# A change to a kernel

A Trainium2 kernel in Tile for eight cores. Each change is traced through the code before it is run; then its result is given, and at the end why.

## The inputs

From the reference program:

~~~python
D_MODEL = 1024
BATCH = 1
SEQ = 1024
DEPTH = 1
ATTN_WIDTH = D_MODEL // 2
ATTN_HEAD_DIM = 64
ATTN_QK_DIM = ATTN_HEAD_DIM // 2
ATTN_HEADS = ATTN_WIDTH // ATTN_HEAD_DIM
POOL_WIDTH = D_MODEL // 4
POOL_WINDOWS = (2, 4, 8, 16)
POOL_GROUPS = len(POOL_WINDOWS)
POOL_GROUP_DIM = POOL_WIDTH // POOL_GROUPS
CONV_WIDTH = D_MODEL // 4
CONV_GROUPS = 4
CONV_K = 3
MIX_WIDTH = ATTN_WIDTH + POOL_WIDTH + CONV_WIDTH
IN_WIDTH = 3 * ATTN_WIDTH + POOL_WIDTH + 3 * CONV_WIDTH
D_FF = ((8 * D_MODEL // 3 + 255) // 256) * 256
Q_BLOCK = 128
EPS = 1e-6
kernel_name = "hymba_style_diffattn_pool_shortconv_encoder"
_drawn_inputs = setup_float32
def setup_float32(seed: int = 0) -> dict:
    key = jax.random.key(0)
    ks = jax.random.split(key, 20)
    f32 = jnp.float32
    n = lambda k, shape, s: jax.random.normal(k, shape, f32) * s
    return {
        "x": n(ks[0], (BATCH, SEQ, D_MODEL), 1.0),
        "c": n(ks[1], (BATCH, D_MODEL), 1.0),
        "w_ada": n(ks[2], (DEPTH, D_MODEL, 6 * D_MODEL), D_MODEL ** -0.5),
        "b_ada": n(ks[3], (DEPTH, 6 * D_MODEL), 0.02),
        "g_mix": 1.0 + n(ks[4], (DEPTH, D_MODEL), 0.1),
        "w_in": n(ks[5], (DEPTH, D_MODEL, IN_WIDTH), D_MODEL ** -0.5),
        "lambda_q1": n(ks[6], (DEPTH, ATTN_QK_DIM), 0.1),
        "lambda_k1": n(ks[7], (DEPTH, ATTN_QK_DIM), 0.1),
        "lambda_q2": n(ks[8], (DEPTH, ATTN_QK_DIM), 0.1),
        "lambda_k2": n(ks[9], (DEPTH, ATTN_QK_DIM), 0.1),
        "g_subln": 1.0 + n(ks[10], (DEPTH, ATTN_WIDTH), 0.1),
        "w_pool": n(ks[11], (DEPTH, POOL_GROUPS, POOL_GROUP_DIM, POOL_GROUP_DIM), POOL_GROUP_DIM ** -0.5),
        "pool_scale": 1.0 + n(ks[12], (DEPTH, POOL_WIDTH), 0.1),
        "conv_w": n(ks[13], (DEPTH, CONV_K, CONV_WIDTH), 0.5),
        "w_out": n(ks[14], (DEPTH, MIX_WIDTH, D_MODEL), MIX_WIDTH ** -0.5),
        "g_ffn": 1.0 + n(ks[15], (DEPTH, D_MODEL), 0.1),
        "w_gate_up": n(ks[16], (DEPTH, D_MODEL, 2 * D_FF), D_MODEL ** -0.5),
        "w_down": n(ks[17], (DEPTH, D_FF, D_MODEL), D_FF ** -0.5),
        "g_final": 1.0 + n(ks[18], (D_MODEL,), 0.1),
    }
def setup_float32(seed=0):
    import zlib
    import numpy as np
    out = dict(_drawn_inputs(seed))
    spreads = {}
    factors = {'lambda_q1': 8.0, 'lambda_k1': 8.0, 'lambda_q2': 6.15, 'lambda_k2': 8.0}
    for name, (base, spread) in spreads.items():
        noise = np.random.default_rng([zlib.crc32(name.encode()), seed]).standard_normal(out[name].shape)
        drawn = base * np.exp(spread * noise) if base else spread * noise
        out[name] = __import__('jax').numpy.asarray(drawn.astype(out[name].dtype))
    for name, factor in factors.items():
        out[name] = (out[name] * factor).astype(out[name].dtype)
    return out
def setup_inputs():
    return {k: jnp.asarray(v).astype(jnp.bfloat16) for k, v in setup_float32(0).items()}
~~~

## The kernel

This version passes the check below. Parts that the changes do not touch are left out, as marked.

~~~python
import contextlib
import numpy as np
import ml_dtypes
from concourse import bass, mybir
from concourse.libnrt import PhysicalAddress, logical_to_physical_core_id
from concourse.replica_groups import get_dma_mask_from_physical
BF = mybir.dt.bfloat16
F32 = mybir.dt.float32
AF = mybir.ActivationFunctionType
ALU = mybir.AluOpType
AX = mybir.AxisListType
ds = bass.ds
EPS = 1e-6
LAMBDA_INIT = 0.2
QSCALE = 32 ** -0.5
GROUPS = [list(range(8))]
A8 = ("core_a", "core_b", "hbm")
def input_shard_spec():
    return {
        "x": (None, A8, None),
        "c": (None, A8),
        "w_ada": (None, A8, None),
        "g_subln": (None, A8),
    }
# ... lines 25 to 29 left out
    aug = np.zeros((8, 5, 4, 1024))
# ... lines 31 to 50 left out
        aug=aug.astype(bf), ct=ct.astype(bf),
        ident=np.eye(128).astype(bf), edge=edge.astype(np.float32),
    )
def kernel(tc, ins, outs):
    with contextlib.ExitStack() as es:
        _body(tc, ins, outs, es)
def _body(tc, ins, outs, es):
    nc = tc.nc
    T = {k: nc.inline_tensor(v, name="tab_" + k) for k, v in _tables().items()}
# ... lines 60 to 62 left out
    PE, ACT, DVE, POOL, SP = nc.tensor, nc.scalar, nc.vector, nc.gpsimd, nc.sync
    SYNC = mybir.DependencyInfo(mybir.DependencyClass.Sync, mybir.DependencyReason.DATA)
# ... lines 65 to 71 left out
    attn = contextlib.ExitStack()
    at_ = attn.enter_context(tc.sbuf_pool(name="at_", bufs=1, side="right"))
    es.enter_context(tc.manual_schedule())
    ACT.preload_act_table_set("natural_log_exp_and_others")
    wz = per.tile([128, 512], BF, name="wz")
    DVE.memset(wz[:], 0.0)
    xo = per.tile([128, 1024], BF, name="xo")
    SP.dma_start(out=xo[:], in_=x)
    crow = per.tile([1, 128], BF, name="crow")
    SP.dma_start(out=crow[:], in_=ins["c"][:, :])
    ident = per.tile([128, 128], BF, name="ident")
    SP.dma_start(out=ident[:], in_=T["ident"][:, :])
    wa = ea.tile([128, 48, 128], BF, name="wa")
    adav = w_ada.rearrange("p (m c) -> p m c", c=128)
    SP.dma_start(out=wa[:, 0:16, :], in_=adav[:, 0:16, :])
    pid = SP.partition_id()
    pid_g = POOL.partition_id()
    G = ea.tile([128, 2, 10, 512], BF, name="G")
    Gv = G[:].rearrange("p a r (j c) -> p a r j c", c=128)
    for a in range(2):
        POOL.memset(Gv[:, a, 0, :, 120:128], 0.0)
        POOL.memset(Gv[:, a, 9, :, 0:8], 0.0)
    sm = per.tile([72, 128], BF, name="sm")
    for (o, n, src) in ((0, 48, ins["b_ada"][0]), (48, 8, ins["g_mix"][0]), (56, 8, ins["g_ffn"][0]),
                        (64, 6, ins["conv_w"][0].rearrange("k c -> (k c)")), (70, 2, ins["pool_scale"][0])):
        POOL.dma_start(out=sm[o:o + n, :], in_=src.rearrange("(a p) -> a p", p=128))
    wbd = mid.tile([128, 2, 128], BF, name="wbd")
    POOL.memset(wbd[:], 0.0)
    QK = at_.tile([128, 4, 1024], BF, name="QK")
    DVE.memset(QK[:].rearrange("p a b -> p (a b)").bitcast(F32), 0.0)
    wr = ea.tile([128, 8, 192], BF, name="wr")
    for s in range(3):
        SP.dma_start(out=wr[:, :, s * 64:(s + 1) * 64],
                     in_=w_in[:, ds(pid * 64 + s * 512, 64)].rearrange("(j p) c -> p j c", p=128))
    for p in range(2):
        SP.dma_start(out=QK[64 + 32 * p:69 + 32 * p, p:p + 3], in_=T["aug"][ds(pid, 1), :, p:p + 3, :].rearrange("o a b c -> (o a) b c"))
    CT = at_.tile([128, 128], BF, name="CT")
    SP.dma_start(out=CT[:], in_=T["ct"][ds(pid, 1)].rearrange("o a c -> (o a) c"))
    lv = per.tile([128, 4, 32], BF, name="lv")
    for i, nm in enumerate(("lambda_q1", "lambda_k1", "lambda_q2", "lambda_k2")):
        SP.dma_start(out=lv[:, i, :], in_=ins[nm][0].partition_broadcast(128))
    gb = per.tile([128, 64], BF, name="gb")
    SP.dma_start(out=gb[:], in_=ins["g_subln"][0].partition_broadcast(128))
    edge = mid.tile([128, 258], F32, name="edge")
    SP.dma_start(out=edge[:], in_=T["edge"][ds(pid, 1)].rearrange("o a b -> (o a) b"))
    for g in range(4):
        b = 64 * (g % 2)
        SP.dma_start(out=wbd[b:b + 64, g // 2, b:b + 64], in_=ins["w_pool"][0, g])
    bulk, issued = [], []
    wpc = wpo.tile([128, 8, 1024], BF, name="wpc", offset=0)
    wo = wpo.tile([128, 8, 1024], BF, name="wo", offset=16384)
    NT = [(i * 512, 512) for i in range(5)] + [(2560, 256)]
    NF = len(NT)
    gsrc = w_gu.rearrange("(j p) c -> p j c", p=128)
    wg, wd = {}, {}
    for h in range(2):
        bulk.append(lambda h=h: SP.dma_start(out=wa[:, 16 + 16 * h:32 + 16 * h, :], in_=adav[:, 16 + 16 * h:32 + 16 * h, :]))
    for h in range(2):
        bulk.append(lambda h=h: SP.dma_start(out=wpc[:, 4 * h:4 * h + 4, :], in_=w_in[512 * h:512 * h + 512, 1536:2560].rearrange("(j p) c -> p j c", p=128)))
    for h in range(2):
        bulk.append(lambda h=h: SP.dma_start(out=wo[:, 4 * h:4 * h + 4, :], in_=w_out[512 * h:512 * h + 512, :].rearrange("(j p) c -> p j c", p=128)))
    def q_gu(pool, i):
        def go(b, h):
            o, n = NT[i]
            if i not in wg:
                wg[i] = pool().tile([128, 2, 8, n], BF, name=f"wg{i}")
            return SP.dma_start(out=wg[i][:, b, 4 * h:4 * h + 4], in_=gsrc[:, 4 * h:4 * h + 4, 2816 * b + o:2816 * b + o + n])
        for b in range(2):
            for h in range(2):
                bulk.append(lambda b=b, h=h: go(b, h))
    def q_dn(i):
        def go(h):
            o, n = NT[i]
            nj = n // 128
            if i not in wd:
                wd[i] = (pools["late1"].tile([128, nj, 1024], BF, name=f"wd{i}") if i < 4 else
                         wpo.tile([128, nj, 1024], BF, name=f"wd{i}", offset=20480 + 8192 * (i - 4)))
            s = slice(h * nj // 2, (h + 1) * nj // 2)
            return SP.dma_start(out=wd[i][:, s], in_=w_dn[o + s.start * 128:o + s.stop * 128, :].rearrange("(j p) c -> p j c", p=128))
        for h in range(2):
            bulk.append(lambda h=h: go(h))
# ... lines 153 to 158 left out
    gfb = per.tile([128, 1024], BF, name="gfb")
    bulk.append(lambda: SP.dma_start(out=gfb[:], in_=ins["g_final"][:].partition_broadcast(128)))
    def pump(n, after=None):
        for _ in range(min(n, len(bulk))):
            d = bulk.pop(0)()
            if len(issued) >= 3:
                tc.add_manual_dep(d.ins, issued[-3].ins.name, SYNC, reason="pace")
            if after is not None:
                tc.add_manual_dep(d.ins, after.ins.name, SYNC, reason="gate")
                after = None
            issued.append(d)
    eps = per.tile([128, 1], F32, name="eps")
    DVE.memset(eps[:], EPS)
    one11 = per.tile([1, 1], BF, name="one11")
    DVE.memset(one11[:], 1.0)
    vaug = at_.tile([128, 8, 2, 65], BF, name="vaug")
    DVE.memset(vaug[:, :, :, 64:65], 1.0)
    def rsqrt(dst, ss, n, tag, bias=eps):
        ln = wk.tile([128, dst.shape[1]], F32, name="ln", tag="ln" + tag)
        ACT.activation(out=ln[:], in_=ss, func=AF.Ln, bias=bias[:], scale=1.0 / n)
        return ACT.activation(out=dst, in_=ln[:], func=AF.Exp, scale=-0.5)
    xoT = per.tile([128, 8, 128], BF, name="xoT")
    madA = ea.tile([128, 8, 16], F32, name="madA")
    madB = per.tile([128, 8, 32], F32, name="madB")
    mpA = per.tile([128, 16], F32, name="mpA")
    mpB = per.tile([128, 32], F32, name="mpB")
    smT = per.tile([128, 72], F32, name="smT")
    modsA = per.tile([128, 16], F32, name="modsA")
    modsB = per.tile([128, 32], F32, name="modsB")
    A1 = per.tile([128, 8], F32, name="A1")
    A2 = per.tile([128, 8], F32, name="A2")
    sh1b = per.tile([128, 8], BF, name="sh1b")
    ps = es.enter_context(tc.psum_pool(name="ps", bufs=1))
    BK = 2048
    pst = ps.tile([128, 512], F32, name="pst", offset=0)
    tp = [ps.tile([128, 4, 128], BF, name=f"tp{a}", offset=(1 + a) * BK) for a in range(2)]
    smp = ps.tile([128, 72], BF, name="smp", offset=3 * BK)
    pq = [ps.tile([128, 512], F32, name=f"pq{h}", offset=(4 + h) * BK) for h in range(2)]
    pvb = ps.tile([128, 64], F32, name="pvb", offset=3 * BK)
    pv = ps.tile([128, 8, 64], F32, name="pv", offset=7 * BK)
    def warm(pt, n):
        for _ in range(n):
            PE.matmul(pt[:], lhsT=wz[:, 0:128], rhs=wz[:], start=True, stop=True)
    dmy = ps.tile([128, 512], F32, name="dmy", offset=6 * BK)
    warm(dmy, 5)
    PE.matmul(pst[:, 0:1], lhsT=crow[:], rhs=one11[:], start=True, stop=True)
    warm(dmy, 2)
    ce = per.tile([128, 1], F32, name="ce")
    cact = per.tile([128, 1], BF, name="cact")
    ss = per.tile([128, 2], F32, name="ss")
    sst = per.tile([128, 1], F32, name="sst")
    rs = per.tile([128, 1], F32, name="rs")
    junk = wk.tile([128, 1024], BF, name="junk", bufs=1)
    xs = wk.tile([128, 1024], BF, name="xs", bufs=1)
    ACT.activation(out=junk[:, 0:512], in_=xo[:, 0:512], func=AF.Square, accum_out=ss[:, 0:1])
    DVE.scalar_tensor_tensor(out=junk[:, 512:1024], in0=xo[:, 512:1024], scalar=1.0, in1=xo[:, 512:1024],
                             op0=ALU.mult, op1=ALU.mult, accum_out=ss[:, 1:2])
    DVE.tensor_tensor(out=sst[:], in0=ss[:, 0:1], in1=ss[:, 1:2], op=ALU.add)
    rsqrt(rs[:], sst[:], 1024, "x")
    ACT.activation(out=ce[:], in_=pst[:, 0:1], func=AF.Exp, scale=-1.0)
    for h in range(2):
        DVE.tensor_scalar(out=xs[:, h * 512:(h + 1) * 512], in0=xo[:, h * 512:(h + 1) * 512], scalar1=rs[:], scalar2=None, op0=ALU.mult)
    DVE.tensor_scalar(out=ce[:], in0=ce[:], scalar1=1.0, scalar2=None, op0=ALU.add)
    DVE.reciprocal(out=ce[:], in_=ce[:])
    DVE.tensor_tensor(out=cact[:], in0=pst[:, 0:1], in1=ce[:], op=ALU.mult)
    for j in range(8):
        PE.transpose(out=tp[j // 4][:, j % 4, :], in_=xs[:, j * 128:(j + 1) * 128], identity=ident[:])
    for m in range(16):
        PE.matmul(pst[:, 16 + m:17 + m], lhsT=wa[:, m, :], rhs=cact[:], start=True, stop=True)
    warm(dmy, 2)
    PE.transpose(out=smp[:], in_=sm[:], identity=ident[0:72, 0:72])
    warm(dmy, 3)
    DVE.tensor_copy(out=xoT[:, 0:4, :], in_=tp[0][:])
    ACT.copy(out=xoT[:, 4:8, :], in_=tp[1][:])
    DVE.tensor_copy(out=mpA[:], in_=pst[:, 16:32])
    ACT.copy(out=smT[:], in_=smp[:])
# ... lines 235 to 245 left out
    DVE.tensor_reduce(out=modsA[:], in_=madA[:].rearrange("p r m -> p m r"), axis=AX.X, op=ALU.add)
    DVE.tensor_tensor(out=modsA[:], in0=modsA[:], in1=smT[:, 0:16], op=ALU.add)
    DVE.scalar_tensor_tensor(out=A1[:], in0=modsA[:, 8:16], scalar=1.0, in1=smT[:, 48:56], op0=ALU.add, op1=ALU.mult)
    gate = DVE.tensor_copy(out=sh1b[:], in_=modsA[:, 0:8])
    pump(7, after=gate)
    ws = ea.tile([128, 8, 192], BF, name="ws")
# ... lines 252 to 261 left out
    qkb = per.tile([128, 1], F32, name="qkb")
    qkbs = per.tile([128, 1], F32, name="qkbs")
    vb = per.tile([128, 64], F32, name="vb")
    DVE.tensor_copy(out=qkb[:], in_=pst[:, 64:65])
    DVE.tensor_scalar(out=qkbs[:], in0=qkb[:], scalar1=QSCALE, scalar2=None, op0=ALU.mult)
    DVE.tensor_copy(out=vb[:], in_=pvb[:])
    hown = mid.tile([128, 8, 144], BF, name="hown")
    for j in range(8):
        DVE.tensor_scalar(out=hown[:, j, 8:136], in0=xoT[:, j, :], scalar1=A1[:, j:j + 1], scalar2=modsA[:, j:j + 1],
                          op0=ALU.mult, op1=ALU.add)
    lp = per.tile([128, 2, 32], F32, name="lp")
    ls = per.tile([128, 2], F32, name="ls")
    neglam = per.tile([128, 1], F32, name="neglam")
    gbs = per.tile([128, 64], F32, name="gbs")
    lv2 = lv[:].rearrange("p (a b) f -> p a b f", b=2)
    DVE.tensor_tensor(out=lp[:], in0=lv2[:, :, 0, :], in1=lv2[:, :, 1, :], op=ALU.mult)
    DVE.tensor_reduce(out=ls[:], in_=lp[:], axis=AX.X, op=ALU.add)
    def qk(j0, j1, h):
        for j in range(j0, j1):
            last = PE.matmul(pq[h][:], lhsT=ws[:, j, 0:128], rhs=Gv[:, j // 4, 1 + 4 * h:5 + 4 * h, j % 4, :],
                             start=(j == 0), stop=(j == 7), skip_group_check=True)
        return last
    qk(0, 4, 1)
    qk(0, 4, 0)
# ... lines 286 to 289 left out
    halo = mid.tile([128, 8, 2, 8], BF, name="halo")
    for a in range(2):
        js = slice(4 * a, 4 * a + 4)
        POOL.tensor_copy(out=halo[:, js, 0, :], in_=Gv[:, a, ds(pid_g, 1), :, 120:128].rearrange("p o j c -> p (o j) c"))
        POOL.tensor_copy(out=halo[:, js, 1, :], in_=Gv[:, a, ds(pid_g + 2, 1), :, 0:8].rearrange("p o j c -> p (o j) c"))
    hv = halo[:].rearrange("p j s c -> p j (s c)")
    POOL.tensor_tensor(out=hv, in0=hv, in1=A1[:].unsqueeze(2).to_broadcast([128, 8, 16]), op=ALU.mult)
    POOL.tensor_tensor(out=hv, in0=hv, in1=modsA[:, 0:8].unsqueeze(2).to_broadcast([128, 8, 16]), op=ALU.add)
    for e in range(2):
        POOL.tensor_scalar(out=hown[:, :, 136 * e:136 * e + 8], in0=halo[:, :, e, :], scalar1=edge[:, e:e + 1],
                           scalar2=None, op0=ALU.mult)
    for h in (1, 0):
        sl = slice(h * 512, (h + 1) * 512)
        if h == 1:
            ACT.activation(out=QK[0:64, 1, sl], in_=pq[h][64:128, :], func=AF.Identity, bias=qkb[64:128, :])
        else:
            DVE.tensor_scalar(out=QK[0:64, 1, sl], in0=pq[h][64:128, :], scalar1=qkb[64:128, :], scalar2=None, op0=ALU.add)
        for p in range(2):
            R = slice(32 * p, 32 * p + 32)
            ACT.activation(out=QK[R, 3 * p, sl], in_=pq[h][R, :], func=AF.Identity, bias=qkbs[R, :], scale=QSCALE)
            if h == 1 and p == 0:
                ACT.activation(out=ls[:], in_=ls[:], func=AF.Exp)
        POOL.tensor_copy(out=QK[0:64, 2, sl], in_=QK[0:64, 1, sl])
    DVE.scalar_tensor_tensor(out=neglam[:], in0=ls[:, 1:2], scalar=-LAMBDA_INIT, in1=ls[:, 0:1],
                             op0=ALU.add, op1=ALU.subtract)
    DVE.scalar_tensor_tensor(out=vb[:], in0=vb[:], scalar=neglam[:], in1=vb[:], op0=ALU.mult, op1=ALU.add)
    DVE.tensor_scalar(out=gbs[:], in0=gb[:], scalar1=1.0 - LAMBDA_INIT, scalar2=None, op0=ALU.mult)
    def vproj(i0, i1):
        for i in range(i0, i1):
            for j in range(8):
                PE.matmul(pv[:, i, :], lhsT=Gv[:, j // 4, 1 + i, j % 4, :], rhs=ws[:, j, 128:192],
                          start=(j == 0), stop=(j == 7))
    asend = per.tile([128, 8, 64], BF, name="asend")
    arecv = per.tile([128, 8, 64], BF, name="arecv")
    mixT = per.tile([128, 8, 128], BF, name="mixT")
    gt1b = per.tile([128, 1024], BF, name="gt1b")
    gt2b = per.tile([128, 1024], BF, name="gt2b")
    AT = at_.tile([128, 8, 64], F32, name="AT")
    asq = per.tile([128, 8], F32, name="asq")
    ars = per.tile([128, 8], F32, name="ars")
    mT = per.tile([32, 128], BF, name="mT")
    up = mid.tile([128, 2, 144], F32, name="up")
    cv = mid.tile([128, 2, 3, 144], F32, name="cv")
    yc = mid.tile([128, 2, 128], F32, name="yc")
    Stiles = {}
    red = {}
    PT = {}
    def S(t, p, h):
        qt = 7 - t
        if (t, p, h) not in Stiles:
            Stiles[t, p, h] = ps.tile([128, 512], F32, name="S", offset=0, bufs=4)
        s = Stiles[t, p, h]
        qs = slice(qt * 128, (qt + 1) * 128)
        a, b = h * 512, (h + 1) * 512
        d0, d1 = qt * 128, (qt + 1) * 128
        if a < d0:
            e = min(b, d0)
            PE.matmul(s[:, 0:e - a], lhsT=QK[:, 3 * p, qs], rhs=QK[:, 1, a:e], start=True, stop=True)
        if b > d1:
            z = max(a, d1)
            PE.matmul(s[:, z - a:512], lhsT=QK[:, 3 * p, qs], rhs=QK[:, 2, z:b], start=True, stop=True)
        if a <= d0 < b:
            PE.matmul(s[:, d0 - a:d1 - a], lhsT=QK[:, 3 * p, qs], rhs=QK[:, 1, d0:d1], start=True, stop=False)
            PE.matmul(s[:, d0 - a:d1 - a], lhsT=CT[:], rhs=ident[:], start=False, stop=True)
    def mx(t, p, h):
        if t not in red:
            red[t] = wk.tile([128, 2, 2], F32, name="red")
        DVE.tensor_reduce(out=red[t][:, p, h:h + 1], in_=Stiles.pop((t, p, h))[:], axis=AX.X, op=ALU.max)
    nms = {}
    nmt = [at_.tile([128, 33], BF, name=f"nm{b}") for b in range(2)]
    for b in range(2):
        POOL.memset(nmt[b][:], 0.0)
    def nmax(t, p0=0, p1=2):
        nms[t] = nmt[t % 2]
        DVE.tensor_reduce(out=nms[t][:, 32 * p0:32 * p1 - 31:32], in_=red[t][:, p0:p1, :], axis=AX.X, op=ALU.max, negate=True)
    OB = {}
    def ob():
        if not OB:
            OB[0] = ps.tile([128, 512], F32, name="OB", offset=6 * BK)
        return OB[0]
    def mr(t, maps=(0, 1)):
        r, a, b = 64 + 32 * maps[0], 32 * maps[0], 32 * maps[-1] + 1
        PE.matmul(ob()[r:r + b - a, 384:512], lhsT=nms[t][:, a:b], rhs=ident[:], start=True, stop=True)
    def mrc(t, maps=(0, 1)):
        qt = 7 - t
        for p in maps:
            r = 64 + 32 * p
            ACT.copy(out=QK[r:r + 1, 3 * p, qt * 128:(qt + 1) * 128], in_=ob()[r:r + 1, 384:512])
    ST = {}
    def st(t, g, maps=(0, 1)):
        qt = 7 - t
        qs = slice(qt * 128, (qt + 1) * 128)
        for p in maps:
            ST[t, g, p] = ps.tile([128, 4, 128], F32, name="ST", offset=4 * BK, bufs=2)
            for ki in range(4):
                kt = 4 * g + ki
                ks = slice(kt * 128, (kt + 1) * 128)
                PE.matmul(ST[t, g, p][:, ki, :], lhsT=QK[:, 2 if kt > qt else 1, ks], rhs=QK[:, 3 * p, qs],
                          start=True, stop=(kt != qt))
                if kt == qt:
                    PE.matmul(ST[t, g, p][:, ki, :], lhsT=ident[:], rhs=CT[:], start=False, stop=True)
    def ex(t, g, maps=(0, 1)):
        if t not in PT:
            PT[t] = at_.tile([128, 2, 8, 128], BF, name="PT", bufs=2)
        for p in maps:
            ACT.activation(out=PT[t][:, p, 4 * g:4 * g + 4, :], in_=ST.pop((t, g, p))[:], func=AF.Exp)
    def pvm(t):
        o = 192 * (t % 2)
        for p in range(2):
            for kt in range(8):
                PE.matmul(ob()[:, o + 65 * p:o + 65 * p + 65], lhsT=PT[t][:, p, kt, :], rhs=vaug[:, kt, p, :],
                          start=(kt == 0), stop=(kt == 7))
        PT.pop(t)
    OS = {}
    def oc(t):
        o = 192 * (t % 2)
        OS[t] = wk.tile([128, 2, 65], F32, name="OS", bufs=3)
        ACT.copy(out=OS[t][:].rearrange("q p c -> q (p c)"), in_=ob()[:, o:o + 130])
    def comb(t):
        O = OS.pop(t)[:] if t < 7 else OS.pop(t)
        rc = wk.tile([128, 2], F32, name="rc")
        DVE.reciprocal(out=rc[:], in_=O[:, :, 64])
        yield
        tt = wk.tile([128, 64], F32, name="tt")
        DVE.scalar_tensor_tensor(out=tt[:], in0=O[:, 0, 0:64], scalar=rc[:, 0:1], in1=vb[:], op0=ALU.mult, op1=ALU.add)
        yield
        DVE.scalar_tensor_tensor(out=AT[:, t, :], in0=O[:, 1, 0:64], scalar=rc[:, 1:2], in1=tt[:], op0=ALU.mult, op1=ALU.add)
        yield
        jk = wk.tile([128, 64], F32, name="jk")
        DVE.scalar_tensor_tensor(out=jk[:], in0=AT[:, t, :], scalar=1.0, in1=AT[:, t, :], op0=ALU.mult, op1=ALU.mult,
                                 accum_out=asq[:, t:t + 1])
        yield
    SQ = at_.tile([128, 6, 64], F32, name="SQ")
    def comb_pool(t):
        O = OS.pop(t)
        rc = wk.tile([128, 2], F32, name="rc")
        DVE.reciprocal(out=rc[:], in_=O[:, :, 64])
        POOL.tensor_scalar(out=AT[:, t, :], in0=O[:, 0, 0:64], scalar1=rc[:, 0:1], scalar2=None, op0=ALU.mult)
        v = wk.tile([128, 64], F32, name="cmb")
        POOL.tensor_scalar(out=v[:], in0=O[:, 1, 0:64], scalar1=rc[:, 1:2], scalar2=None, op0=ALU.mult)
        POOL.tensor_tensor(out=v[:], in0=v[:], in1=vb[:], op=ALU.add)
        POOL.tensor_tensor(out=AT[:, t, :], in0=AT[:, t, :], in1=v[:], op=ALU.add)
        POOL.tensor_tensor(out=SQ[:, t, :], in0=AT[:, t, :], in1=AT[:, t, :], op=ALU.mult)
    def squares(t0, t1):
        DVE.tensor_reduce(out=asq[:, t0:t1], in_=SQ[:, t0:t1, :], axis=AX.X, op=ALU.add)
    def subln(t0, t1):
        rsqrt(ars[:, t0:t1], asq[:, t0:t1], 64, "a")
        for t in range(t0, t1):
            DVE.scalar_tensor_tensor(out=asend[:, 7 - t, :], in0=AT[:, t, :], scalar=ars[:, t:t + 1],
                                     in1=gbs[:], op0=ALU.mult, op1=ALU.mult)
    def misc(dt=F32, n=512):
        return ps.tile([128, n], dt, name="misc", offset=7 * BK)
    def f_ada():
        pt = misc()
        for m in range(32):
            PE.matmul(pt[:, m:m + 1], lhsT=wa[:, 16 + m, :], rhs=cact[:], start=True, stop=True)
        yield
        ACT.copy(out=mpB[:], in_=pt[:, 0:32])
        with tc.collective(replica_groups=GROUPS, shared_outs=[madB[:]], sems=1) as cc:
            inc = cc.remote_dma_broadcast_einops(madB[:], mpB[:], remote_sem=cc.sems[0], repeat="R p f -> S p R f")
            cc.wait_inc(cc.sems[0], inc, acquire=[madB[:]])
    def f_mods():
        DVE.tensor_reduce(out=modsB[:], in_=madB[:].rearrange("p r m -> p m r"), axis=AX.X, op=ALU.add)
        DVE.tensor_tensor(out=modsB[:], in0=modsB[:], in1=smT[:, 16:48], op=ALU.add)
        DVE.scalar_tensor_tensor(out=A2[:], in0=modsB[:, 16:24], scalar=1.0, in1=smT[:, 56:64], op0=ALU.add, op1=ALU.mult)
        mb = wk.tile([128, 32], BF, name="mb")
        DVE.tensor_copy(out=mb[:], in_=modsB[:])
        pt = misc(BF, 128)
        PE.transpose(out=pt[0:32, :], in_=mb[:], identity=ident[:])
        yield
        ACT.copy(out=mT[:], in_=pt[0:32, :])
    def f_row(m0, dst, h):
        pt = misc()
        for jj in range(4):
            m = m0 + 4 * h + jj
            PE.matmul(pt[:, jj * 128:(jj + 1) * 128], lhsT=ident[0:32, m:m + 1].to_broadcast([32, 128]), rhs=mT[:],
                      start=True, stop=True)
        yield
        ACT.copy(out=dst[:, h * 512:(h + 1) * 512], in_=pt[:])
    def f_pc(m, dst, then=None):
        pt = misc()
        for j in range(8):
            PE.matmul(pt[:, 0:144], lhsT=wpc[:, j, m * 128:(m + 1) * 128], rhs=hown[:, j, :], start=(j == 0), stop=(j == 7))
        yield
        ACT.copy(out=dst, in_=pt[:, 0:144])
        if then:
            then()
    s2t = mid.tile([128, 2, 143], F32, name="s2t")
    s4t = mid.tile([128, 2, 141], F32, name="s4t")
    s8t = mid.tile([128, 137], F32, name="s8t")
    s16t = mid.tile([128, 129], F32, name="s16t")
    dT = mid.tile([128, 2, 128], BF, name="dT")
    def f_pool():
        POOL.tensor_tensor(out=s2t[:], in0=up[:, :, 0:143], in1=up[:, :, 1:144], op=ALU.add)
        POOL.tensor_tensor(out=s4t[:], in0=s2t[:, :, 0:141], in1=s2t[:, :, 2:143], op=ALU.add)
        POOL.tensor_tensor(out=s8t[:], in0=s4t[:, 1, 0:137], in1=s4t[:, 1, 4:141], op=ALU.add)
        POOL.tensor_tensor(out=s16t[:], in0=s8t[:, 0:129], in1=s8t[:, 8:137], op=ALU.add)
        tot = [s2t[0:64, 0, 7:135], s4t[64:128, 0, 6:134], s8t[0:64, 4:132], s16t[64:128, 0:128]]
        for g in range(4):
            P = slice(64 * (g % 2), 64 * (g % 2) + 64)
            m_ = wk.tile([128, 128], F32, name="m_")
            c0 = 2 + 128 * (g // 2)
            POOL.tensor_tensor(out=m_[P, :], in0=tot[g], in1=edge[P, c0:c0 + 128], op=ALU.mult)
            POOL.tensor_tensor(out=dT[P, g // 2, :], in0=m_[P, :], in1=up[P, g // 2, 8:136], op=ALU.subtract)
    def conv():
        u = wk.tile([128, 2, 144], F32, name="u", bufs=1)
        DVE.tensor_tensor(out=u[:], in0=cv[:, :, 1, :], in1=cv[:, :, 0, :], op=ALU.mult)
        for t in range(2):
            DVE.tensor_scalar(out=yc[:, t, :], in0=u[:, t, 7:135], scalar1=smT[:, 64 + t:65 + t], scalar2=None, op0=ALU.mult)
        for k in (1, 2):
            for t in range(2):
                DVE.scalar_tensor_tensor(out=yc[:, t, :], in0=u[:, t, 7 + k:135 + k], scalar=smT[:, 64 + 2 * k + t:65 + 2 * k + t],
                                         in1=yc[:, t, :], op0=ALU.mult, op1=ALU.add)
        DVE.tensor_tensor(out=mixT[:, 6:8, :], in0=yc[:], in1=cv[:, :, 2, 8:136], op=ALU.mult)
    def f_wbd():
        pt = misc()
        for t in range(2):
            PE.matmul(pt[:, t * 128:(t + 1) * 128], lhsT=wbd[:, t, :], rhs=dT[:, t, :], start=True, stop=True)
        yield
        for t in range(2):
            ACT.activation(out=mixT[:, 4 + t, :], in_=pt[:, t * 128:(t + 1) * 128], func=AF.Copy, scale=smT[:, 70 + t:71 + t])
    pcv = {}
    def pcm(t, n):
        if t not in pcv:
            pcv[t] = ps.tile([128, 3, 144], F32, name=f"pcv{t}", offset=(3 + 2 * t) * BK)
        m = (6, 4, 2)[n] + t
        for j in range(8):
            PE.matmul(pcv[t][:, n, :], lhsT=wpc[:, j, m * 128:(m + 1) * 128], rhs=hown[:, j, :], start=(j == 0), stop=(j == 7))
    fillB = {0: f_ada(), 3: f_mods(), 4: f_row(0, gt1b, 0), 5: f_row(0, gt1b, 1)}
    fillA = {1: f_pc(0, up[:, 0, :]), 2: f_pc(1, up[:, 1, :], f_pool)}
    blocks = ((0, 1), (1, 1), (0, 0), (1, 0))
    vproj(0, 3)
    S(0, 0, 1)
    S(0, 0, 0)
    vproj(3, 5)
    S(0, 1, 1)
    S(0, 1, 0)
    vproj(5, 8)
    ACT.copy(out=vaug[:, :, 0, 0:64], in_=pv[:])
    ACT.activation(out=vaug[:, :, 1, 0:64], in_=pv[:], func=AF.Copy, scale=neglam[:])
    for p in range(2):
        mx(0, p, 1)
        mx(0, p, 0)
        nmax(0, p, p + 1)
    mr(0, (0,))
    mrc(0, (0,))
    for b in blocks[0:2]:
        S(1, *b)
    st(0, 0, (0,))
    ex(0, 0, (0,))
    mr(0, (1,))
    mrc(0, (1,))
    for b in blocks[2:4]:
        S(1, *b)
    st(0, 0, (1,))
    ex(0, 0, (1,))
    def scale_out(j, eng=DVE):
        eng.tensor_tensor(out=wo[:, j, :], in0=wo[:, j, :], in1=gt1b[:], op=ALU.mult)
    none = iter(())
    fa = none
    for t in range(8):
        if t > 0:
            st(t, 0)
        if t < 7:
            for b in blocks:
                mx(t + 1, *b)
            nmax(t + 1)
        for _ in fa:
            pass
        if t > 0:
            ex(t, 0)
            pvm(t - 1)
            oc(t - 1)
        if t < 6:
            S(t + 2, *blocks[0])
            S(t + 2, *blocks[1])
        if t < 7:
            mr(t + 1)
            mrc(t + 1)
        st(t, 1)
        if 1 < t < 7:
            comb_pool(t - 2)
        for k in {6: (4, 5)}.get(t, ()):
            scale_out(k)
        ex(t, 1)
        if t == 6:
            for k in (2, 3):
                scale_out(k, POOL)
        fb = fillB.get(t, none)
        next(fb, None)
        if t < 6:
            S(t + 2, *blocks[2])
            S(t + 2, *blocks[3])
        for _ in fb:
            pass
        if t == 1:
            early.close()
            pools["late1"] = es.enter_context(tc.sbuf_pool(name="late1", bufs=1, reuse_waits="tile"))
            pump(12)
        if t == 6:
# ... lines 590 to 593 left out
            pcm(0, 0)
        fa = fillA.get(t, none)
        next(fa, None)
    PARTS = ((0, 512), (512, 256), (768, 256))
    py = [ps.tile([128, w], F32, name=f"py{h}", offset=h * BK) for h, (c, w) in enumerate(PARTS)]
    def out_proj(lhs, rhs, h, start=False, stop=False):
        c, w = PARTS[h]
        PE.matmul(py[h][:], lhsT=lhs, rhs=rhs[:, c:c + w], start=start, stop=stop, skip_group_check=True)
    pcm(0, 1)
    scale_out(0)
    for _ in comb(6):
        pass
    squares(4, 5)
    rsqrt(ars[:, 4:7], asq[:, 4:7], 64, "a")
    pvm(7)
    OS[7] = OB[0][:, 192:322].rearrange("q (p c) -> q p c", p=2)
    for _ in comb(7):
        pass
    rsqrt(ars[:, 7:8], asq[:, 7:8], 64, "a")
# ... lines 613 to 620 left out
    for h in range(3):
        out_proj(ident[:], xo, h, start=True)
    attn.close()
    pools["late2"] = es.enter_context(tc.sbuf_pool(name="late2", bufs=1, side="right", reuse_waits="tile"))
    with tc.collective(replica_groups=GROUPS, shared_outs=[arecv[:]], sems=1) as cc:
        inc = cc.remote_dma_broadcast_einops(arecv[:], asend[:], remote_sem=cc.sems[0], rearrange="R p S f -> S p R f")
        cc.wait_inc(cc.sems[0], inc, acquire=[arecv[:]])
    h2T = xoT
    pa = ps.tile([128, 4, 128], BF, name="pa", offset=4 * BK)
    dm = ps.tile([128, 512], F32, name="dmy2", offset=4 * BK)
    prow = [ps.tile([128, 512], F32, name=f"prow{h}", offset=(5 + h) * BK) for h in range(2)]
    av = arecv[:].rearrange("p r f -> p (r f)")
    pump(100, after=sent)
    for t in range(2):
        ACT.copy(out=cv[:, t], in_=pcv[t][:])
    scale_out(6, POOL)
    scale_out(1)
    scale_out(7)
    conv()
    s1v = per.tile([128, 3], F32, name="s1v")
# ... lines 641 to 643 left out
        PE.transpose(out=pa[:, j, :], in_=av[:, j * 128:(j + 1) * 128], identity=ident[:])
# ... lines 645 to 647 left out
        ACT.copy(out=mixT[:, j:j + 2, :], in_=pa[:, j:j + 2, :])
    for h in range(3):
        for j in (0, 1, 2, 3, 7, 6):
            out_proj(mixT[:, j, :], wo[:, j, :], h, stop=(j == 6))
        jk2 = wk.tile([128, 1024], BF, name="junk", bufs=1)
# ... lines 653 to 655 left out
        for jj in range(4):
# ... lines 657 to 659 left out
    x1h = wpo.tile([128, 1024], BF, name="x1h", offset=0)
    pre = per.tile([128, 2], F32, name="pre")
    r1 = per.tile([128, 1], F32, name="r1")
    dr = per.tile([128, 128], BF, name="dr")
    def fold(sv):
        DVE.tensor_tensor(out=pre[:, 0:1], in0=sv[:, 0:1], in1=sv[:, 1:2], op=ALU.add)
        DVE.tensor_scalar(out=pre[:, 1:2], in0=pre[:, 0:1], scalar1=1.0 / 1024, scalar2=EPS, op0=ALU.mult, op1=ALU.add)
    DVE.tensor_copy(out=x1h[:, 0:512], in_=py[0][:])
    fold(s1v)
    DVE.tensor_copy(out=x1h[:, 512:768], in_=py[1][:])
    DVE.tensor_copy(out=x1h[:, 768:1024], in_=py[2][:])
# ... lines 671 to 673 left out
    pa2 = [ps.tile([128, 4, 128], F32, name=f"pa2{b}", offset=(3 + 4 * b) * BK) for b in range(2)]
# ... lines 675 to 686 left out
        DVE.tensor_copy(out=gt2b[:, h * 512:(h + 1) * 512], in_=prow[h][:])
    ACT.preload_act_table_set("silu_and_others")
    pgu = [[ps.tile([128, 4, 128], F32, name=f"pgu{b}{i}", offset=(4 + 2 * i + b) * BK) for b in range(2)] for i in range(2)]
    pd = py
    aT = {}
    def gateup(i):
# ... lines 693 to 700 left out
        sg = wk.tile([128, 4, 128], F32, name="sg")
        ACT.activation(out=sg[:, 0:nj], in_=t[0][:, 0:nj], func=AF.Silu)
        aT[i] = wk.tile([128, 4, 128], BF, name="aT", bufs=3)
        for k in {2: (0,), 3: (1, 2), 4: (3,), 5: (4, 5)}.get(i, ()):
            scale_dn(k)
        DVE.tensor_tensor(out=aT[i][:, 0:nj], in0=t[1][:, 0:nj], in1=sg[:, 0:nj], op=ALU.mult)
    def scale_dn(i):
        nj = NT[i][1] // 128
        for a in range(0, nj, 2):
            DVE.tensor_tensor(out=wd[i][:, a:a + 2], in0=wd[i][:, a:a + 2],
                              in1=gt2b[:].unsqueeze(1).to_broadcast([128, 2, 1024]), op=ALU.mult)
    def down(i, h):
        c, w = PARTS[h]
        nj = NT[i][1] // 128
        for j in range(nj):
            PE.matmul(pd[h][:], lhsT=aT[i][:, j, :], rhs=wd[i][:, j, c:c + w],
                      start=False, stop=(i == NF - 1 and j == nj - 1), skip_group_check=True)
# ... lines 718 to 723 left out
    ev = [wpo.tile([128, 7, 256], BF, name=f"ev{q}", offset=4096 * q) for q in range(4)]
    evs = wpo.tile([128, 4, 256], BF, name="evs", offset=16384)
    xg = [gt1b[:].bitcast(F32), mixT[:].rearrange("p a b -> p (a b)").bitcast(F32)]
    s2v = per.tile([128, 3], F32, name="s2v")
    for h, (c, w) in enumerate(PARTS):
        down(NF - 2, h)
        down(NF - 1, h)
        jk2 = wk.tile([128, 1024], BF, name="junk", bufs=1)
# ... lines 732 to 734 left out
    r2 = per.tile([128, 1], F32, name="r2")
# ... lines 736 to 738 left out
    DVE.tensor_tensor(out=xg[1][:, 256:512], in0=pd[2][:], in1=gfb[:, c:c + w], op=ALU.mult)
# ... lines 740 to 760 left out
        SP.dma_start(out=out[0:128, q * 256:q * 256 + 512].rearrange("p (q f) -> p q f", q=2), in_=evs[:, q:q + 2, :], cond=(pid == 0))
    for q in range(4):
        SP.dma_start(out=out[128:1024, q * 256:(q + 1) * 256].rearrange("(r p) f -> p r f", p=128), in_=ev[q][:], cond=(pid == 0))
~~~

## The check

Each version is built for the chip and then run in the instruction-level simulator with its race detector on. The run must end, and the outputs must be finite and agree with the reference within bounds. A version can fail by a data race, a semaphore race, a deadlock, NaN or inf, wrong values, a read of memory that it has not written, or a refusal by the build. The simulator fills memory that was never written with NaN and refuses most reads of bytes that still belong to an earlier tile. Tile gives a tile its slot at its first write; tiles of one tag take their slots in the order in which the code first writes them, while other ready work may be reordered; a deadlock over slots is found when the kernel is built. The race detector takes semaphore waits and drains, with what follows from them, as order. Queue order serves between TensorE's matmuls and transposes, except in the row-tile case below; on another engine it does not order a compute instruction's write after an earlier compute instruction's read, whatever the distance. It also counts as data races, when nothing orders them, two engines on one PSUM bank and 32-partition quadrant, reads included; two matmuls from different row tiles of one tiling mode into one bank and quadrant; and two Pool instructions in which different Q7 cores both read or both write the same 16 partitions, the cores being counted from each operand's start partition. A wait on an engine's compute instruction covers its earlier compute instructions. Most reads of SBUF or PSUM bytes last written under another tensor's name are refused, padding included.

## Change 1, to the kernel above

~~~diff
--- before.py
+++ after.py
@@ -97,14 +97,14 @@
         POOL.dma_start(out=sm[o:o + n, :], in_=src.rearrange("(a p) -> a p", p=128))
     wbd = mid.tile([128, 2, 128], BF, name="wbd")
     POOL.memset(wbd[:], 0.0)
-    QK = at_.tile([128, 4, 1024], BF, name="QK")
-    DVE.memset(QK[:].rearrange("p a b -> p (a b)").bitcast(F32), 0.0)
+    QK = at_.tile([128, 3, 1024], BF, name="QK")
+    KR = [slice(64 * p, 64 * p + 37) for p in range(2)]
     wr = ea.tile([128, 8, 192], BF, name="wr")
     for s in range(3):
         SP.dma_start(out=wr[:, :, s * 64:(s + 1) * 64],
                      in_=w_in[:, ds(pid * 64 + s * 512, 64)].rearrange("(j p) c -> p j c", p=128))
     for p in range(2):
-        SP.dma_start(out=QK[64 + 32 * p:69 + 32 * p, p:p + 3], in_=T["aug"][ds(pid, 1), :, p:p + 3, :].rearrange("o a b c -> (o a) b c"))
+        SP.dma_start(out=QK[64 * p + 32:64 * p + 37, :], in_=T["aug"][ds(pid, 1), :, 0:3, :].rearrange("o a b c -> (o a) b c"))
     CT = at_.tile([128, 128], BF, name="CT")
     SP.dma_start(out=CT[:], in_=T["ct"][ds(pid, 1)].rearrange("o a c -> (o a) c"))
     lv = per.tile([128, 4, 32], BF, name="lv")
@@ -195,11 +195,11 @@
     smp = ps.tile([128, 72], BF, name="smp", offset=3 * BK)
     pq = [ps.tile([128, 512], F32, name=f"pq{h}", offset=(4 + h) * BK) for h in range(2)]
     pvb = ps.tile([128, 64], F32, name="pvb", offset=3 * BK)
-    pv = ps.tile([128, 8, 64], F32, name="pv", offset=7 * BK)
+    pv = ps.tile([128, 8, 64], F32, name="pv", offset=6 * BK)
     def warm(pt, n):
         for _ in range(n):
             PE.matmul(pt[:], lhsT=wz[:, 0:128], rhs=wz[:], start=True, stop=True)
-    dmy = ps.tile([128, 512], F32, name="dmy", offset=6 * BK)
+    dmy = ps.tile([128, 512], F32, name="dmy", offset=7 * BK)
     warm(dmy, 5)
     PE.matmul(pst[:, 0:1], lhsT=crow[:], rhs=one11[:], start=True, stop=True)
     warm(dmy, 2)
@@ -300,16 +300,17 @@
                            scalar2=None, op0=ALU.mult)
     for h in (1, 0):
         sl = slice(h * 512, (h + 1) * 512)
+        for p in range(2):
+            D, RK, RQ = slice(64 * p, 64 * p + 32), slice(64 + 32 * p, 96 + 32 * p), slice(32 * p, 32 * p + 32)
+            if p == 0:
+                ACT.activation(out=QK[D, 1, sl], in_=pq[h][RK, :], func=AF.Identity, bias=qkb[RK, :])
+                ACT.activation(out=QK[D, 0, sl], in_=pq[h][RQ, :], func=AF.Identity, bias=qkbs[RQ, :], scale=QSCALE)
+            else:
+                DVE.tensor_scalar(out=QK[D, 1, sl], in0=pq[h][RK, :], scalar1=qkb[RK, :], scalar2=None, op0=ALU.add)
+                DVE.tensor_scalar(out=QK[D, 0, sl], in0=pq[h][RQ, :], scalar1=QSCALE, scalar2=qkbs[RQ, :], op0=ALU.mult, op1=ALU.add)
+            POOL.tensor_copy(out=QK[D, 2, sl], in_=QK[D, 1, sl])
         if h == 1:
-            ACT.activation(out=QK[0:64, 1, sl], in_=pq[h][64:128, :], func=AF.Identity, bias=qkb[64:128, :])
-        else:
-            DVE.tensor_scalar(out=QK[0:64, 1, sl], in0=pq[h][64:128, :], scalar1=qkb[64:128, :], scalar2=None, op0=ALU.add)
-        for p in range(2):
-            R = slice(32 * p, 32 * p + 32)
-            ACT.activation(out=QK[R, 3 * p, sl], in_=pq[h][R, :], func=AF.Identity, bias=qkbs[R, :], scale=QSCALE)
-            if h == 1 and p == 0:
-                ACT.activation(out=ls[:], in_=ls[:], func=AF.Exp)
-        POOL.tensor_copy(out=QK[0:64, 2, sl], in_=QK[0:64, 1, sl])
+            ACT.activation(out=ls[:], in_=ls[:], func=AF.Exp)
     DVE.scalar_tensor_tensor(out=neglam[:], in0=ls[:, 1:2], scalar=-LAMBDA_INIT, in1=ls[:, 0:1],
                              op0=ALU.add, op1=ALU.subtract)
     DVE.scalar_tensor_tensor(out=vb[:], in0=vb[:], scalar=neglam[:], in1=vb[:], op0=ALU.mult, op1=ALU.add)
@@ -334,59 +335,59 @@
     Stiles = {}
     red = {}
     PT = {}
-    def S(t, p, h):
+    def S(t, h):
         qt = 7 - t
-        if (t, p, h) not in Stiles:
-            Stiles[t, p, h] = ps.tile([128, 512], F32, name="S", offset=0, bufs=4)
-        s = Stiles[t, p, h]
+        s = Stiles[t, h] = ps.tile([128, 2, 512], F32, name="S", offset=0, bufs=2)
         qs = slice(qt * 128, (qt + 1) * 128)
         a, b = h * 512, (h + 1) * 512
         d0, d1 = qt * 128, (qt + 1) * 128
-        if a < d0:
-            e = min(b, d0)
-            PE.matmul(s[:, 0:e - a], lhsT=QK[:, 3 * p, qs], rhs=QK[:, 1, a:e], start=True, stop=True)
-        if b > d1:
-            z = max(a, d1)
-            PE.matmul(s[:, z - a:512], lhsT=QK[:, 3 * p, qs], rhs=QK[:, 2, z:b], start=True, stop=True)
-        if a <= d0 < b:
-            PE.matmul(s[:, d0 - a:d1 - a], lhsT=QK[:, 3 * p, qs], rhs=QK[:, 1, d0:d1], start=True, stop=False)
-            PE.matmul(s[:, d0 - a:d1 - a], lhsT=CT[:], rhs=ident[:], start=False, stop=True)
-    def mx(t, p, h):
+        e, z = min(b, d0), max(a, d1)
+        diag = a <= d0 < b
+        for k0, k1, slot, dg in ((a, e, 1, False), (z, b, 2, False), (d0, d1 if diag else d0, 1, True)):
+            if k0 < k1:
+                for p in range(2):
+                    PE.matmul(s[:, p, k0 - a:k1 - a], lhsT=QK[KR[p], 0, qs], rhs=QK[KR[p], slot, k0:k1], start=True, stop=not dg)
+        if diag:
+            for p in range(2):
+                PE.matmul(s[:, p, d0 - a:d1 - a], lhsT=CT[:], rhs=ident[:], start=False, stop=True)
+    def mx(t, h, maps=slice(0, 2)):
         if t not in red:
             red[t] = wk.tile([128, 2, 2], F32, name="red")
-        DVE.tensor_reduce(out=red[t][:, p, h:h + 1], in_=Stiles.pop((t, p, h))[:], axis=AX.X, op=ALU.max)
+        DVE.tensor_reduce(out=red[t][:, maps, h], in_=Stiles[t, h][:, maps], axis=AX.X, op=ALU.max)
     nms = {}
-    nmt = [at_.tile([128, 33], BF, name=f"nm{b}") for b in range(2)]
+    nmt = [at_.tile([128, 97], BF, name=f"nm{b}") for b in range(2)]
     for b in range(2):
         POOL.memset(nmt[b][:], 0.0)
     def nmax(t, p0=0, p1=2):
         nms[t] = nmt[t % 2]
-        DVE.tensor_reduce(out=nms[t][:, 32 * p0:32 * p1 - 31:32], in_=red[t][:, p0:p1, :], axis=AX.X, op=ALU.max, negate=True)
+        DVE.tensor_reduce(out=nms[t][:, 32 + 64 * p0:64 * p1 - 31:64], in_=red[t][:, p0:p1, :], axis=AX.X, op=ALU.max, negate=True)
     OB = {}
     def ob():
         if not OB:
-            OB[0] = ps.tile([128, 512], F32, name="OB", offset=6 * BK)
+            OB[0] = ps.tile([128, 512], F32, name="OB", offset=7 * BK)
         return OB[0]
     def mr(t, maps=(0, 1)):
-        r, a, b = 64 + 32 * maps[0], 32 * maps[0], 32 * maps[-1] + 1
-        PE.matmul(ob()[r:r + b - a, 384:512], lhsT=nms[t][:, a:b], rhs=ident[:], start=True, stop=True)
+        m = 97 if 1 in maps else 33
+        PE.matmul(ob()[0:m, 0:128], lhsT=nms[t][:, 0:m], rhs=ident[:], start=True, stop=True)
     def mrc(t, maps=(0, 1)):
         qt = 7 - t
         for p in maps:
-            r = 64 + 32 * p
-            ACT.copy(out=QK[r:r + 1, 3 * p, qt * 128:(qt + 1) * 128], in_=ob()[r:r + 1, 384:512])
+            r = 64 * p + 32
+            ACT.copy(out=QK[r:r + 1, 0, qt * 128:(qt + 1) * 128], in_=ob()[r:r + 1, 0:128])
     ST = {}
     def st(t, g, maps=(0, 1)):
         qt = 7 - t
         qs = slice(qt * 128, (qt + 1) * 128)
         for p in maps:
-            ST[t, g, p] = ps.tile([128, 4, 128], F32, name="ST", offset=4 * BK, bufs=2)
-            for ki in range(4):
-                kt = 4 * g + ki
-                ks = slice(kt * 128, (kt + 1) * 128)
-                PE.matmul(ST[t, g, p][:, ki, :], lhsT=QK[:, 2 if kt > qt else 1, ks], rhs=QK[:, 3 * p, qs],
+            ST[t, g, p] = ps.tile([128, 4, 128], F32, name="ST", offset=4 * BK, bufs=3)
+        for ki in range(4):
+            kt = 4 * g + ki
+            ks = slice(kt * 128, (kt + 1) * 128)
+            for p in maps:
+                PE.matmul(ST[t, g, p][:, ki, :], lhsT=QK[KR[p], 2 if kt > qt else 1, ks], rhs=QK[KR[p], 0, qs],
                           start=True, stop=(kt != qt))
-                if kt == qt:
+            if kt == qt:
+                for p in maps:
                     PE.matmul(ST[t, g, p][:, ki, :], lhsT=ident[:], rhs=CT[:], start=False, stop=True)
     def ex(t, g, maps=(0, 1)):
         if t not in PT:
@@ -394,7 +395,7 @@
         for p in maps:
             ACT.activation(out=PT[t][:, p, 4 * g:4 * g + 4, :], in_=ST.pop((t, g, p))[:], func=AF.Exp)
     def pvm(t):
-        o = 192 * (t % 2)
+        o = 0
         for p in range(2):
             for kt in range(8):
                 PE.matmul(ob()[:, o + 65 * p:o + 65 * p + 65], lhsT=PT[t][:, p, kt, :], rhs=vaug[:, kt, p, :],
@@ -402,7 +403,7 @@
         PT.pop(t)
     OS = {}
     def oc(t):
-        o = 192 * (t % 2)
+        o = 0
         OS[t] = wk.tile([128, 2, 65], F32, name="OS", bufs=3)
         ACT.copy(out=OS[t][:].rearrange("q p c -> q (p c)"), in_=ob()[:, o:o + 130])
     def comb(t):
@@ -437,14 +438,17 @@
         for t in range(t0, t1):
             DVE.scalar_tensor_tensor(out=asend[:, 7 - t, :], in0=AT[:, t, :], scalar=ars[:, t:t + 1],
                                      in1=gbs[:], op0=ALU.mult, op1=ALU.mult)
-    def misc(dt=F32, n=512):
-        return ps.tile([128, n], dt, name="misc", offset=7 * BK)
-    def f_ada():
-        pt = misc()
-        for m in range(32):
-            PE.matmul(pt[:, m:m + 1], lhsT=wa[:, 16 + m, :], rhs=cact[:], start=True, stop=True)
-        yield
-        ACT.copy(out=mpB[:], in_=pt[:, 0:32])
+    def misc(dt=F32, n=256):
+        t = ob()[:, 256:512]
+        return (t.bitcast(dt) if dt == BF else t)[:, 0:n]
+    pada = {}
+    def ada(m0, m1):
+        if not pada:
+            pada[0] = misc()
+        for m in range(m0, m1):
+            PE.matmul(pada[0][:, m:m + 1], lhsT=wa[:, 16 + m, :], rhs=cact[:], start=True, stop=True)
+    def ada_send():
+        ACT.copy(out=mpB[:], in_=pada[0][:, 0:32])
         with tc.collective(replica_groups=GROUPS, shared_outs=[madB[:]], sems=1) as cc:
             inc = cc.remote_dma_broadcast_einops(madB[:], mpB[:], remote_sem=cc.sems[0], repeat="R p f -> S p R f")
             cc.wait_inc(cc.sems[0], inc, acquire=[madB[:]])
@@ -460,12 +464,12 @@
         ACT.copy(out=mT[:], in_=pt[0:32, :])
     def f_row(m0, dst, h):
         pt = misc()
-        for jj in range(4):
-            m = m0 + 4 * h + jj
+        for jj in range(2):
+            m = m0 + 2 * h + jj
             PE.matmul(pt[:, jj * 128:(jj + 1) * 128], lhsT=ident[0:32, m:m + 1].to_broadcast([32, 128]), rhs=mT[:],
                       start=True, stop=True)
         yield
-        ACT.copy(out=dst[:, h * 512:(h + 1) * 512], in_=pt[:])
+        ACT.copy(out=dst[:, h * 256:(h + 1) * 256], in_=pt[:])
     def f_pc(m, dst, then=None):
         pt = misc()
         for j in range(8):
@@ -515,32 +519,28 @@
         m = (6, 4, 2)[n] + t
         for j in range(8):
             PE.matmul(pcv[t][:, n, :], lhsT=wpc[:, j, m * 128:(m + 1) * 128], rhs=hown[:, j, :], start=(j == 0), stop=(j == 7))
-    fillB = {0: f_ada(), 3: f_mods(), 4: f_row(0, gt1b, 0), 5: f_row(0, gt1b, 1)}
-    fillA = {1: f_pc(0, up[:, 0, :]), 2: f_pc(1, up[:, 1, :], f_pool)}
-    blocks = ((0, 1), (1, 1), (0, 0), (1, 0))
+    fillB = {4: f_mods(), 5: f_row(0, gt1b, 0), 6: f_row(0, gt1b, 1)}
+    fillA = {3: f_pc(0, up[:, 0, :]), 4: f_pc(1, up[:, 1, :], f_pool), 5: f_row(0, gt1b, 2), 6: f_row(0, gt1b, 3)}
     vproj(0, 3)
-    S(0, 0, 1)
-    S(0, 0, 0)
+    S(0, 1)
     vproj(3, 5)
-    S(0, 1, 1)
-    S(0, 1, 0)
+    S(0, 0)
     vproj(5, 8)
     ACT.copy(out=vaug[:, :, 0, 0:64], in_=pv[:])
     ACT.activation(out=vaug[:, :, 1, 0:64], in_=pv[:], func=AF.Copy, scale=neglam[:])
     for p in range(2):
-        mx(0, p, 1)
-        mx(0, p, 0)
+        mx(0, 1, slice(p, p + 1))
+        mx(0, 0, slice(p, p + 1))
         nmax(0, p, p + 1)
     mr(0, (0,))
     mrc(0, (0,))
-    for b in blocks[0:2]:
-        S(1, *b)
     st(0, 0, (0,))
     ex(0, 0, (0,))
+    S(1, 1)
+    ada(0, 16)
     mr(0, (1,))
     mrc(0, (1,))
-    for b in blocks[2:4]:
-        S(1, *b)
+    S(1, 0)
     st(0, 0, (1,))
     ex(0, 0, (1,))
     def scale_out(j, eng=DVE):
@@ -551,8 +551,8 @@
         if t > 0:
             st(t, 0)
         if t < 7:
-            for b in blocks:
-                mx(t + 1, *b)
+            mx(t + 1, 1)
+            mx(t + 1, 0)
             nmax(t + 1)
         for _ in fa:
             pass
@@ -561,8 +561,10 @@
             pvm(t - 1)
             oc(t - 1)
         if t < 6:
-            S(t + 2, *blocks[0])
-            S(t + 2, *blocks[1])
+            S(t + 2, 1)
+        if t == 0:
+            ada(16, 32)
+            ada_send()
         if t < 7:
             mr(t + 1)
             mrc(t + 1)
@@ -578,8 +580,7 @@
         fb = fillB.get(t, none)
         next(fb, None)
         if t < 6:
-            S(t + 2, *blocks[2])
-            S(t + 2, *blocks[3])
+            S(t + 2, 0)
         for _ in fb:
             pass
         if t == 1:
@@ -606,7 +607,7 @@
     squares(4, 5)
     rsqrt(ars[:, 4:7], asq[:, 4:7], 64, "a")
     pvm(7)
-    OS[7] = OB[0][:, 192:322].rearrange("q (p c) -> q p c", p=2)
+    OS[7] = OB[0][:, 0:130].rearrange("q (p c) -> q p c", p=2)
     for _ in comb(7):
         pass
     rsqrt(ars[:, 7:8], asq[:, 7:8], 64, "a")
~~~

### Trace

1. Hunks in order.
- QK goes from 4 to 3 slots; its DVE memset goes; `KR` is rows 0:37 and 64:101; the aug DMA writes rows 32:37 and 96:101.
- `pv` goes to bank 6, `dmy` to bank 7.
- The QK fill: map 0 on ACT, map 1 on DVE, the Pool copy per map.
- `S` becomes a two-bank tile, bufs=2; `mx`, `nmax`, `nmt` (97 columns), `mr` and `mrc` follow; `OB` goes to bank 7; `ST` has 3 slots, banks 4 to 6.
- `pvm` and `oc` use columns 0:130 always.
- `misc` becomes columns 256:512 of `OB`; `f_ada` becomes `ada` and `ada_send`.
- `f_row` covers 256 columns instead of 512.
- `fillA` and `fillB` are re-timed; the preamble and loop calls change.
- `OS[7]` reads columns 0:130.

2. QK bytes. With the memset gone, is any row read unwritten? `KR[p]` is 32 data rows plus 5. Slots 0 and 1 at `QK[D, ...]` are written for both h and both p; slot 2 by the Pool copy; rows 64p+32:64p+37 by the DMA in all three slots. Rows 37:64 and 101:128 are never read now. The old map-1 query took aug index 3, the new one takes index 0; their equality lies in `_tables`, which is partly left out. Nothing printed contradicts it.

3. Fill operands. For p=1, `RK`=96:128, `D`=64:96 and `RQ`=32:64 start on legal quadrants, and each PSUM input has its scalar on the same partitions. ACT and DVE both read `pq[h]`, but in different quadrants: 64:96 and 0:32 against 96:128 and 32:64.

4. Pool copies. Copy p=1 starts at partition 64, so Q7 cores counted from its start differ from those of a 128-partition Pool instruction. Do two cores meet on the same QK bytes? The p=0 copies touch 0:32, the p=1 copies 64:96, each time with the same cores, and no other Pool instruction touches QK. Neighbours (`hown`, the `nmt` memsets) use other tensors, with different cores on partitions 64:96 and no printed wait between. If the detector counts partitions regardless of bytes, this is a possible race. In the old `f_pool`, `dT[P, ...]` at 64:128 likewise has full-height Pool work near it on other tensors, which speaks for counting by memory. This remains a small risk.

5. Row tiles. K=37 at start 0 or 64 gives two row tiles. Can both write one bank? In `S`, `s[:, p]` is 2 KiB per p, so map 0 takes the even bank and map 1 the odd one. In `ST` each p has its own tile. Bank 4 holds (0,0,p0), then (0,1,p1), but `ex` for the first is read by ACT before the slot is given again, which orders the two. `CT` matmuls use all 128 rows, another tiling mode, in queue order. The Trainium skill raises the collision for different row tiles in one bank and quadrant; none is found here.

6. `S` ranges and accumulation. t=0 (qt=7): h=1 gives 512:896 slot 1 and diagonal 896:1024; h=0 gives 0:512. t=4 (qt=3): h=1 gives 512:1024 slot 2; h=0 gives 0:384 and the diagonal. t=7: h=0 gives 128:512 and diagonal 0:128; h=1 gives 512:1024. Every column is covered. The Trainium skill says a `first_mm` clears bits over the whole bank in its quadrants; the diagonal comes last and only the `CT` add follows it in that bank. In `ST` the `CT` add precedes the next `ki`. Partial sums survive.

7. `S` slots. Order is S(0,1), S(0,0), S(1,1), S(1,0). Both `mx(0,1)` calls precede S(1,1), and both `mx(0,0)` calls precede S(1,0). In the loop `mx(t+1,1)` precedes S(t+2,1). No slot cycle appears.

8. `nmax` and `mr`. Columns are 32:97:64, so 32 and 96; the single-map forms give 32:33 and 96:97. `mr(0,(1,))` writes rows 0:97, and the copy reads row 96. `nmt` is zeroed on all 97 columns. This matches aug rows 32 and 96.

9. Bank 7. `mr` at 0:128, `pvm` at 0:130 and `misc` at 256:512 share one tensor, so same-bank engine pairs are serialised through it. `pvm` groups run whole, as do `f_pc` groups; a later start flag clears bits, not data. `ada(0,16)` leaves data for `ada_send`, and `mr(0,(1,))` between them leaves columns 256:288 alone. `misc(BF, 128)` is a view of the same tensor. `wa` is last read at t=0, before `early.close()` at t=1.

10. `f_row` timing. Who writes all 1024 columns of `gt1b` before its first read? `dst[:, h * 256:(h + 1) * 256]` needs h=0..3.
- t=5: `fillB[5]` is h=0, drained in that trip: columns 0:256.
- End of t=5: `fillA[5]` is h=2; `next` issues only its matmuls; the ACT copy runs at `for _ in fa` in t=6: 512:768.
- t=6: `fillB[6]` is h=1, started at `next(fb, None)` and drained afterwards: 256:512.
- End of t=6: `fillA[6]` is h=3, copied in t=7: 768:1024.

11. The readers. The unchanged line `for k in {6: (4, 5)}.get(t, ()): scale_out(k)` runs in t=6 before `ex(6, 1)`, hence before `fb` of that trip. `scale_out` reads `in1=gt1b[:]`, all 1024 columns. At that point 256:512 and 768:1024 have no writer. `scale_out(2, POOL)` and `scale_out(3, POOL)` also precede `fb`. Could an earlier line have filled them? `gt1b` is created once after the projection, and the only writers printed are the `f_row` generators; the left-out lines in the t=6 block come after these reads. Before the change, h=0 drained at t=4 and h=1 at t=5, so the tile was complete by t=6.

12. Could the scheduler repair the order? Dependencies follow traced order: the read comes before the writes in the code, so the later `f_row` copies must wait for the reads. The missing columns are read as never-written bytes on every schedule, and `wo` rows 2 to 5 take NaN into `py`.

13. After the loop, `f_wbd` needs 256 columns, which `misc` offers; `OS[7]` at 0:130 agrees with `pvm(7)`.

14. Weighing. The Pool core question of step 4 is possible and earlier in time, but rests on a reading that the old code speaks against. The half-written `gt1b` at t=6 is certain. The forecast is a read of memory never written, with NaN in the outputs as its consequence.

Verdict before the run: it reads memory that it has not written, or goes out of bounds (chance of passing: 4 in 100).

### Result

The version read memory that it had not written, or went out of bounds.

~~~text
concourse.bass_interp.WorkerFailure: Worker process crashed during simulation: 1 (exit code 1), 2 (exit code 1), 3 (exit code 1), 4 (exit code 1), 5 (exit code 1), 6 (exit code 1), 7 (exit code 1), 8 (exit code 1)
Worker 1 raised RuntimeError: Attempt to read data for sbuf tensor gt1b_375 (id: 59) accessed memory that's partially uninitialized
(The other workers' errors are in this exception's `raised`, and on stderr.)
~~~

## Trying a fix

Steps 10 and 11 found this. The partially uninitialized `gt1b_375` is `gt1b` at the first `scale_out` of t=6, with columns 256:512 and 768:1024 unwritten. All four quarters must be copied before it; starting `fillB` and `fillA` one trip earlier does so and keeps the narrower `f_row`.

~~~diff
--- before.py
+++ after.py
@@ -520,6 +520,6 @@
         for j in range(8):
             PE.matmul(pcv[t][:, n, :], lhsT=wpc[:, j, m * 128:(m + 1) * 128], rhs=hown[:, j, :], start=(j == 0), stop=(j == 7))
-    fillB = {4: f_mods(), 5: f_row(0, gt1b, 0), 6: f_row(0, gt1b, 1)}
-    fillA = {3: f_pc(0, up[:, 0, :]), 4: f_pc(1, up[:, 1, :], f_pool), 5: f_row(0, gt1b, 2), 6: f_row(0, gt1b, 3)}
+    fillB = {3: f_mods(), 4: f_row(0, gt1b, 0), 5: f_row(0, gt1b, 1)}
+    fillA = {2: f_pc(0, up[:, 0, :]), 3: f_pc(1, up[:, 1, :], f_pool), 4: f_row(0, gt1b, 2), 5: f_row(0, gt1b, 3)}
     vproj(0, 3)
     S(0, 1)
~~~

Quarters 0 and 1 drain in t=4 and t=5, quarter 2 early in t=5, and quarter 3 early in t=6 before `scale_out(4)`. `f_mods` stands at t=3, as in the kernel above, so `mT` precedes every row. Each `misc` view is copied before the next is filled. The remaining risk is a race or a wrong value behind the first error, such as the Pool cores on QK or the aug index; both look unlikely. Chance of passing: 77 in 100.

The patched version passed the check.

The pass confirms that re-timing all seven `fillB` and `fillA` entries one trip earlier cures the fault; the patched version was not run on a chip. It adds no wait beyond what the data needs and keeps the 256-column `f_row`, giving up only the later placement of those entries. Moving the four `scale_out` calls behind the last row copy is another place to mend.

## Why change 1 failed

The rule is the check's: memory that was never written must as a rule not be read. In the kernel before the change, each `f_row` call copied 512 columns and the two calls drained in trips 4 and 5, so the tile was whole before its readers. A chip would be harmed too (not run): `gt1b` has no earlier writer in the printed code, so columns 256:512 and 768:1024 of `wo` blocks 2 to 5 would be multiplied by leftover SBUF bytes, giving wrong projections.

The trace in hindsight. Steps 10 and 11 decided it by listing the quarters written before the trip-6 reads.

Step 4 draws too much from the old `f_pool`. Its full-height work on `s8t` and `s16t` is on other tensors, but `s2t` is summed from `up[:, :, 0:143]` and `dT` reads `up[P, g // 2, 8:136]`: at 64:128 different cores read the same bytes, and that kernel still passed. The chain from `s2t` through `s4t` to `dT` orders that pair, so that this pair was not reported says nothing of how the detector counts, and the check names partitions, not bytes.

Step 12's "take NaN into `py`" and step 14's NaN in the outputs did not happen: the simulator refused the read first.

Step 2's equality of the two aug indices rested on the left-out `_tables`. The patched version keeps the new `QK` layout and Pool copies and passes, which settles both doubts for the simulator, not the chip.

To carry over. When a buffer's fill is split into more, smaller generator steps, list which columns are copied by each trip, counting a deferred copy in the trip that drains it, and compare that with the first read of the whole buffer.
